# A change to a kernel

A Trainium2 kernel in raw Bass. Each change is traced through the code before it is run; then its result is given, and at the end why.

## The inputs

From the reference program:

~~~python
D_MODEL = 1024
BATCH = 1
SEQ = 1024
DEPTH = 1
CHUNK = 64
POOL_WIDTH = 1024
POOL_WINDOWS = (2, 4, 8, 16)
POOL_GROUPS = len(POOL_WINDOWS)
POOL_GROUP_WIDTH = POOL_WIDTH // POOL_GROUPS
HGRN_WIDTH = 1024
HGRN_EXPAND = 128
HGRN_HEADS = HGRN_WIDTH // HGRN_EXPAND
HGRN_HEAD_V = HGRN_WIDTH // HGRN_HEADS
MIX_WIDTH = POOL_WIDTH + HGRN_WIDTH
IN_WIDTH = 2 * POOL_WIDTH + 4 * HGRN_WIDTH
EPS = 1e-6
MIX_WIDTH_2 = D_MODEL
HEAD_DIM = 64
ATTN_WIDTH = MIX_WIDTH_2 // 2
ATTN_HEADS = ATTN_WIDTH // HEAD_DIM
SGU_WIDTH = MIX_WIDTH_2 - ATTN_WIDTH
SGU_GROUP_DIM = 64
SGU_GROUPS = SGU_WIDTH // SGU_GROUP_DIM
SGU_CHUNK = 128
DILATED_PATTERNS = ((128, 1), (512, 4), (2048, 16))
BLOCK_Q = 128
ROPE_THETA = 500000.0
ROT_DIM = HEAD_DIM // 4
ROT_HALF = ROT_DIM // 2
D_FF = ((8 * D_MODEL // 3 + 255) // 256) * 256
IN_PROJ_WIDTH = 3 * ATTN_WIDTH + 2 * SGU_WIDTH
RMS_EPS = 1e-6
LN_EPS = 1e-5
_drawn_inputs = setup_inputs
def setup_inputs(seed=0):
    out = dict(first_inputs(seed))
    for name, value in second_inputs(seed + 1).items():
        if name != "x":
            out[name + "_2"] = value
    return out
def setup_inputs(seed=0):
    import zlib
    import numpy as np
    out = dict(_drawn_inputs(seed))
    spreads = {}
    factors = {'ada_b': 3.178,
     'pool_scale': 12.975,
     'hgrn_norm_w': 10.055,
     'sgu_ln_gain_2': 6.401,
     'sgu_ln_bias_2': 35.819}
    for name, (base, spread) in spreads.items():
        noise = np.random.default_rng([zlib.crc32(name.encode()), seed]).standard_normal(out[name].shape)
        drawn = base * np.exp(spread * noise) if base else spread * noise
        out[name] = __import__('jax').numpy.asarray(drawn.astype(out[name].dtype))
    for name, factor in factors.items():
        out[name] = (out[name] * factor).astype(out[name].dtype)
    return out
~~~

## The kernel

This version passes the check below. Parts that the changes do not touch are left out, as marked.

~~~python
import math
from contextlib import ExitStack
import numpy as np
import concourse.bass as bass
import concourse.mybir as mybir
F32 = mybir.dt.float32
F32R = mybir.dt.float32r
I32 = mybir.dt.int32
ACT = mybir.ActivationFunctionType
ALU = mybir.AluOpType
AX = mybir.AxisListType
P = 128
D = 1024
S = 1024
KT = D // P
NT = S // P
HALF = 512
# ... lines 18 to 21 left out
NL = len(SPANS)
# ... lines 23 to 32 left out
D_FF = 2816
FT = D_FF // P
# ... lines 35 to 54 left out
U_DOWN = U_OUT2
RAW = 4
PRODUCTS = ["A11", "S2", "S1", "S3", "A22", "A12", "S4"]
FIRST_PRODUCTS = ["A11", "A12", "S2", "S1", "S3", "A22", "S4"]
NPR = len(PRODUCTS)
OUT = {name: a + 1 for a, name in enumerate(("U2", "U3", "C22", "U4", "C21", "C11", "C12"))}
READ_BY = {"S2": "U2", "S1": "U4", "S3": "U3", "A22": "C21", "A12": "C11", "S4": "C12"}
W_SLOT = {"A11": 0, "S2": 1, "S1": 2, "A12": 3, "S3": 4, "A22": 5, "S4": 6}
X_OF = {"A11": "B11", "S2": "T2", "S1": "T1", "S3": "T3", "A22": "T4", "A12": "B21", "S4": "B22"}
BANK_OF = {name: b for b, name in enumerate(FIRST_PRODUCTS)}
DOWN = ["P1", "P2", "P6", "P7", "P5", "P4", "P3"]
DJ = FT // 2
# ... lines 67 to 73 stand in the diff
D_P7, D_P6 = 18, 21
D_SUM = {}
for _n in range(D_P7, D_P6 + DJ):
# ... lines 77 to 82 left out
OJ = 8
ON = NPR * OJ
# ... lines 85 to 88 left out
T_GROUPS = OJ // 2
# ... lines 90 to 92 left out
S0_BASE, SPAT_BASE, FREQ_BASE = 4 * T_GROUPS, 64 * T_GROUPS, 64 * T_GROUPS
# ... lines 94 to 97 left out
YB0 = ON - O_TAIL + 4
QJ = 4
QN = NPR * QJ
# ... lines 101 to 111 stand in the diff
    return HI0 + (n + 1 + 4 * of_b if n < 4 else 2 * n + 1 + of_b)
def down_steps():
    return [(n, DOWN[n // DJ], n % DJ) for n in range(DN)]
TASKS = 11
SPAN_TASK = [4, 5, 7, 8, 9]
# ... lines 117 to 124 left out
M_NORM, M_LN, M_SGU, M_ATT = 0, 7, 8, 9
M_RES = [1, 10, 16]
T_BASE = [0, 2 * KT, 4 * KT, 5 * KT, 6 * KT]
# ... lines 128 to 131 left out
def program(nc, ap):
    ctx = ExitStack()
    with ctx:
# ... lines 135 to 140 left out
        h_lo = sb("h_lo", [P, KT, S], F32R)
        h_lo_at = nc.sbuf_base - KT * S * 4
        w_raw = sb("w_raw", [P, RAW, 1024])
        w_raw_at = nc.sbuf_base - RAW * 1024 * 4
        w_hi = sb("w_hi", [P, 2, 1024], F32R)
        w_hi_at = nc.sbuf_base - 2 * 1024 * 4
        w_lo = sb("w_lo", [P, 2, 1024], F32R)
        w_lo_at = nc.sbuf_base - 2 * 1024 * 4
        arena = sb("arena", [P, 27 * PAGE])
        arena_at = nc.sbuf_base - 27 * PAGE * 4
        ident = sb("ident", [P, P])
        ones = sb("ones", [P, P])
# ... lines 153 to 156 left out
        def rounded_pages(name, i, n):
            return nc.alloc_sbuf_tensor_at(name, [P, n * PAGE], F32R, offset=arena_at + i * PAGE * 4)
        t4_hi, t3_lo, t3_hi, t1_lo, t4_lo, t1_hi = [
# ... lines 160 to 162 left out
        def page(i, n=1):
            return arena[:, i * PAGE:(i + n) * PAGE]
# ... lines 165 to 181 left out
        rstd = st[:, 80:88]
# ... lines 183 to 219 left out
        ob = {"B11": spare[:, :, HALF:], "B12": spare_lo[:, :, HALF:], "B22": spare_lo[:, :, 0:HALF], "B21": spare[:, :, 0:HALF]}
        ob.update({"T2": ob["B11"], "T4": ob["B11"], "T3": ob["B12"], "T1": ob["B12"]})
        O_A = {"P1": "A11", "P7": "S3", "P6": "A11", "P5": "A21", "P4": "A22", "P3": "A22", "P2": "A12"}
        oa_ring = nc.alloc_sbuf_tensor_at("oa_ring", [P, RAW * 1024], F32R, offset=w_raw_at).rearrange("p (s e c) -> p s e c", e=2, c=HALF)
        oa_last = rounded_pages("oa_last", 0, 8).rearrange("p (i e h c) -> p i e h c", e=2, h=2, c=HALF)
# ... lines 225 to 241 stand in the diff
            if j < 2:
                return [x[:, j, kk * HALF:(kk + 1) * HALF] for x in (w_hi, w_lo)]
            return [oa_last[:, 2 * (j - 2) + kk, e, 0, :] for e in range(2)]
        def out_b(n):
            return [x[:, n % 4 // 2, n % 2 * HALF:(n % 2 + 1) * HALF] for x in (w_hi, w_lo)]
# ... lines 247 to 255 left out
        att_o = q_b
        POST_ROW = page(24)
        ROW_F = page(26)
        c11, c12, c21, c22 = [
# ... lines 260 to 264 left out
        b_tile = {"B21": [b21[:, j, :] for j in range(DJ)], "B12": [b12[:, j, :] for j in range(DJ)], "B22": b22,
                  "B11": [w_raw[:, j // 2, (j % 2) * HALF:(j % 2 + 1) * HALF] for j in range(8)]
                  + [b21[:, 11, :], b12[:, 11, :], page(2)[:, HALF:]]}
        a_ring = [halves(19, 1)[:, 0, :], halves(19, 1)[:, 1, :], halves(23, 1)[:, 0, :], halves(23, 1)[:, 1, :]]
        XB, XA = tiles(10, 4), tiles(4, 4)
        as_raw = {name: halves(24, 2)[:, a, :] for a, name in enumerate(("S1", "S2", "S3", "S4"))}
        def four(x):
            return x.rearrange("p a c -> p (a c)").rearrange("p (k c) -> p k c", c=HALF)
        x_hi = {"T2": four(h_hi[:, 0:2, :]), "B22": four(h_hi[:, 2:4, :]), "B11": four(h_hi[:, 4:6, :]),
                "B21": four(h_hi[:, 6:8, :]), "T1": t1_hi, "T3": t3_hi, "T4": t4_hi}
# ... lines 275 to 286 stand in the diff
            return x[:, 0:HALF] if name[2] == "1" else x[:, HALF:]
        p1_of, silu_of, u2_of, u3_of = [[page((23, 16)[par] if a < 2 else (2, 17)[par])[:, (a % 2) * HALF:(a % 2 + 1) * HALF]
# ... lines 289 to 294 left out
        raw_in = [sem(f"raw_in{i}") for i in range(RAW)]
# ... lines 296 to 303 left out
        ss_done, ms_done, sqrt_done, rstd_done = sem("ss_done"), sem("ms_done"), sem("sqrt_done"), sem("rstd_done")
        xn_done, tr_full, hi_done, lo_tmp, lo_done = (sem("xn_done"), sem("tr_full"), sem("hi_done"),
# ... lines 306 to 334 left out
        out_sent, mixn_done = sem("out_sent"), sem("mixn_done")
        spilled_a = sem("spilled_a")
        s0_done, s_done_w, gw_round, gw_hi, gw_ready, gp_done = (sem("s0_done"), sem("s_done_w"), sem("gw_round"),
                                                                 sem("gw_hi"), sem("gw_ready"), sem("gp_done"))
# ... lines 339 to 342 left out
        a_in, a_ready = [sem(f"a_in{j}") for j in range(4)], sem("a_ready")
        b_in = [(s_, 32) for s_ in ada_in] + [(bias_in, 16), (freq_in, FREQ_BASE + 16)]
        b22_taken, t_sum, t_rounded = sem("b22_taken"), sem("t_sum"), sem("t_rounded")
        x_ready = {"T1": sem("t1_ready"), "T2": sem("t2_ready"), "T3": sem("t3_ready"), "T4": sem("t4_ready"),
                   "B22": sem("b22_ready")}
        ln2_done = sem("ln2_done")
        o_step, o_hi, oa_lo, ob_lo, o_ssum, o_tsum, o_sums, o_p1 = (yb_full, sp_hi, sp_lo, v_done, kd_done, pg_done, pd_done, gsig_done)
# ... lines 350 to 369 left out
        def _(sp):
# ... lines 371 to 471 left out
            sp.wait_ge(tr_full, T_BASE[3] + 4)
            for t in T_ORDER[:4]:
                load_x(t)
            def load_pair(i, par):
                load(2 * par, slot_fm(2 * par), gate_fm[i])
                load(2 * par + 1, slot_fm(2 * par + 1), up_fm[i])
            def raw_free(i):
                sp.wait_ge(gw_ready, NPR * i + 6)
# ... lines 480 to 487 left out
            def even_stores(j):
# ... lines 489 to 492 left out
                for a, (name, x) in enumerate((("P5", "S1"), ("P6", "S2"), ("P3", "S4"))):
                    sp.wait_ge(as_done, 4 * j + (2 + a))
                    store(name, j, as_raw[x], even_sent)
            def load_a(n):
                sp.dma_start(a_ring[n % 4], act_op[n // DJ, n % DJ]).then_inc(a_in[n % 4], 16)
# ... lines 498 to 509 stand in the diff
            raw_free(1)
            load_pair(3, 1)
# ... lines 512 to 524 left out
            for s in range(4):
                if s % 2 == 0:
                    sp.wait_ge(s_done_w, 4 * (FT - 2 + s // 2))
# ... lines 528 to 533 left out
            for n in range(4, 6):
                sp.wait_ge(a_ready, n - 3)
                load_a(n)
            even_stores(DJ - 1)
            sp.wait_ge(gp_done, GP0)
            sp.wait_ge(sums_out, OUT0)
            for j in range(8, DJ):
                sp.dma_start(b_tile["B11"][j], down_b[0][0][:, j, :]).then_inc(b_in[0][0], 16)
# ... lines 542 to 566 left out
        def _(pool):
            unit_scale = ones[:].rearrange("p (a n) -> p a n", a=1).to_broadcast([P, KT, P])
            def split(u, s, landed, after, by_act=0):
                c = s % 2
                raw = w_raw[:, s, :]
# ... lines 572 to 598 left out
            def a_sum(name, j):
                A11, A12, A21, A22 = [o_raw[x][j] for x in ("A11", "A12", "A21", "A22")]
# ... lines 601 to 618 left out
            for n, name, j in out_steps():
                pool.wait_ge(o_hi, 2 * n + 2)
                hi, lo = out_b(n)
# ... lines 622 to 632 left out
            for s in range(4):
                pool.wait_ge(o_hi, 2 * ON + 2 * s + 2)
                for kk in range(2):
                    hi, lo = in2_first(s, kk)
# ... lines 637 to 643 left out
            def q_sum(name, j):
                A11, A12, A21, A22, S3 = [q_raw[x][:, j, :] for x in ("A11", "A12", "A21", "A22", "S3")]
                B11, B12, B22, B21, T2, T1 = [q_tile[x][:, j, :] for x in ("B11", "B12", "B22", "B21", "T2", "T1")]
# ... lines 647 to 651 left out
                elif name == "T1":
                    pool.wait_ge(o_ssum, Q_POOL0 + Q_POOL["T2"] + j + 1)
# ... lines 654 to 657 left out
                elif name == "S1":
                    pool.wait_ge(*raw_ready(j))
                    pool.wait_ge(o_ssum, Q_POOL0 + Q_POOL["S3"] + j + 1)
                    out, x, y, op = A21, A21, A22, ALU.add
                elif name == "T4":
                    pool.wait_ge(ob_lo, Q_BLO + j + 1)
# ... lines 664 to 670 stand in the diff
            for name in ("B12", "B22"):
                pool.wait_ge(*landed_q(name))
            for j in range(QJ):
                q_sum("T3", j)
            for name in ("B11", "B21"):
                pool.wait_ge(*landed_q(name))
            pool.wait_ge(sgu_full, SGU_G)
# ... lines 678 to 683 stand in the diff
                TT(lo, q_tile[Q_TILE[name]][:, j, :], hi.bitcast(F32), ALU.subtract).then_inc(ob_lo, 1)
                if n == 3:
                    for i in range(QJ):
                        q_sum("S3", i)
                if 4 <= n < 8:
# ... lines 689 to 719 stand in the diff
                    TT(x_lo[name][:, k, :], raw[:, k, :], x_hi[name][:, k, :].bitcast(F32), ALU.subtract).then_inc(x_ready[name], 1)
            for k in range(4):
                pool.wait_ge(t_rounded, 12 + k + 1)
                TT(x_lo["T4"][:, k, :], r21[:, k, :], x_hi["T4"][:, k, :].bitcast(F32), ALU.subtract).then_inc(x_ready["T4"], 1)
            def pair_lo(i, par):
                for q, name in enumerate(PRODUCTS):
                    hi, lo = w_slot(name)
                    pool.wait_ge(gw_hi, NPR * i + (q + 1 - NPR))
                    TT(lo, product_raw(name, par), hi.bitcast(F32), ALU.subtract).then_inc(gw_ready, 1)
            pair_lo(1, 1)
            with pool.Fori(1, FT // 2) as j:
                for par in range(2):
# ... lines 732 to 738 stand in the diff
            def fm_k(c, o, k, half):
                wh = w_hi[:, c, k * P:(k + 1) * P]
                wl = w_lo[:, c, k * P:(k + 1) * P]
                xh = h_hi[:, k, half * HALF:(half + 1) * HALF]
                xl = h_lo[:, k, half * HALF:(half + 1) * HALF]
# ... lines 744 to 753 left out
            def tm_rows(c, kk, k, t, start, stop):
                xh = h_hi[:, k, t * P:(t + 1) * P]
                xl = h_lo[:, k, t * P:(t + 1) * P]
                wh = w_hi[:, c, kk * HALF:(kk + 1) * HALF]
                wl = w_lo[:, c, kk * HALF:(kk + 1) * HALF]
# ... lines 759 to 957 left out
            def out_tile(n, j, t):
                at = slice(t * P, (t + 1) * P)
                ah, al = out_a(n)
                bh, bl = out_b(n)
# ... lines 962 to 994 left out
            def in2_unit(j, half):
                for kk in range(2):
                    wh, wl = in2_first(j, kk)
                    k = 2 * j + kk
                    for t in range(4 * half, 4 * half + 4):
                        xh, xl = h_hi[:, k, t * P:(t + 1) * P], h_lo[:, k, t * P:(t + 1) * P]
# ... lines 1001 to 1090 left out
            def q_transpose(k):
                for t in range(NT):
                    mm = pe.transpose(blocks128(two_banks(Q_SLOT[k]), t), (att_o, u_b)[k // 4][:, t, (k % 4) * P:(k % 4 + 1) * P], ident[:])
                mm.then_inc(tr_full, 1)
            def q_out(n, j, t):
                at = slice(t * P, (t + 1) * P)
                ah, al = q_a(n)
                bh, bl = q_b2(n)
                o = psum[:, 4 * (n // QJ % 2) + t, :]
                pe.matmul(o, ah[:, at], bh, start=(j == 0), stop=False)
# ... lines 1101 to 1107 stand in the diff
            pe.wait_ge(s_moved, N)
            q_transpose(5)
# ... lines 1110 to 1114 left out
            for n, name, j in q_steps():
                if n == 2:
                    pe.wait_ge(ao_done, 2 * NT)
                    pe.wait_ge(mixn_done, 2 * NT)
# ... lines 1119 to 1131 left out
                elif j == 0 and n > 2 * QJ:
                    pe.wait_ge(o_sums, Q_C0 + O_C[{3: "X", 4: "U3", 5: "U4", 6: "C21"}[n // QJ]] + 4)
# ... lines 1134 to 1138 left out
            for n in range(QN - O_TAIL, QN):
                q_operands(n)
            for t in range(4):
# ... lines 1142 to 1149 stand in the diff
                return pe.matmul(o, wl[:, at], xh, start=False, stop=(k == 3))
            def b_transpose(k):
                if k >= 2:
                    pe.wait_ge(x_ready["B22"], k - 1)
                for e in range(2):
# ... lines 1155 to 1157 left out
                    mm.then_inc(tr_full, 1)
            pe.wait_ge(xn_done, 2 * NT + 4)
            pe.wait_ge(o_sums, Q_C0 + O_C["C12"] + 4)
            transpose_half(4, 1, range(4))
            pe.wait_ge(o_sums, Q_C0 + O_C["C11"] + 1)
            pe.wait_ge(gw_ready, 1)
# ... lines 1164 to 1176 stand in the diff
            b_transpose(1)
            for q, name in enumerate(FIRST_PRODUCTS):
                if q < 2:
                    continue
                pe.wait_ge(gw_ready, q + 1)
                if name == "S3":
                    pe.wait_ge(x_ready["B22"], 4)
                for k in range(4):
                    if name == "S2" and k < 2:
                        b_transpose(k + 2)
                    pe.wait_ge(x_ready[X_OF[name]], k + 1)
                    mm = gu_k(name, k)
                mm.then_inc(gp_done, 1)
            def gu_pair(i):
                for q, name in enumerate(PRODUCTS):
                    pe.wait_ge(gw_ready, NPR * i + (q + 1))
                    if name == "A11":
                        pe.wait_ge(p1_done, i)
                    else:
                        pe.wait_ge(sums_out, NPR * i + (OUT[READ_BY[name]] - NPR))
                    for k in range(4):
                        mm = gu_k(name, k)
                    mm.then_inc(gp_done, 1)
            with pe.Fori(1, FT) as i:
                gu_pair(i)
            pe.wait_ge(p1_done, FT)
# ... lines 1203 to 1210 stand in the diff
                return pe.matmul(o, al, bh, start=False, stop=(j == DJ - 1))
            def operands(n):
                pe.wait_ge(a_ready, n + 1)
                pe.wait_ge(gw_ready, GW0 + n + 1)
            for n, name, j in down_steps():
# ... lines 1216 to 1219 left out
                    pe.wait_ge(sums_out, OUT0 + D_FREE[n // DJ])
                if n < DN - D_TAIL:
                    operands(n)
# ... lines 1223 to 1232 stand in the diff
        def _(act):
            A = act.activation
            def copy(out, in_):
                return A(out, in_, ACT.Copy)
# ... lines 1237 to 1243 left out
            def take_hi(n, mul=None, order=range(KT)):
                for a, k in enumerate(order):
                    act.wait_ge(tr_full, T_BASE[n] + a + 1)
                    src = two_banks(T_SLOTS[n][a % len(T_SLOTS[n])])
                    if mul is None:
                        copy(h_hi[:, k, :], src).then_inc(hi_done, 1)
                    else:
                        A(h_hi[:, k, :], src, ACT.Identity, scale=mul(k)).then_inc(hi_done, 1)
            def take_hi_half(n, half, mul):
                for k in range(KT):
                    act.wait_ge(tr_full, T_BASE[n] + KT * (1 - half) + k + 1)
                    A(h_hi[:, k, half * HALF:(half + 1) * HALF], psum[:, half_bank(n, half) + k % 4, :], ACT.Identity,
                      scale=mul(k)).then_inc(hi_done, 1)
# ... lines 1257 to 1439 left out
            def out_x(pair, e=0):
                x = (XO, XR)[e]
                for a, t in enumerate(PAIRS[pair]):
                    act.wait_ge(res_done, NT * e + 2 * pair + a + 1)
                    act.wait_ge(ss_done, (NT, 32)[e] + 2 * pair + a)
                    A(page(25), x[:, t, :], ACT.Square, accum_out=ss[:, t:t + 1]).then_inc(ss_done, 1)
                    act.dma_start(x_mid[e][t], x[:, t, :]).then_inc(spilled_a if e and pair < 2 else spilled[e], 16)
# ... lines 1447 to 1530 left out
            def pt_copy(n):
# ... lines 1532 to 1535 left out
                copy(probs_t[n % 2][:, 0:w], two_banks(2)[:, 0:w]).then_inc(pt_done, 1)
# ... lines 1537 to 1539 left out
            for n in range(N + 2):
# ... lines 1541 to 1552 left out
                if n >= N_SGU_NORM and n % 8 == 4 and (n - 12) // 8 < NT - 1:
                    for t in range(0 if n == N_SGU_NORM else (n - 12) // 8, (n - 12) // 8 + 1):
                        act.wait_ge(ao_done, 2 * t + 2)
                        mix_square(att_o, NT + t, t, t)
            act.wait_ge(ao_done, 2 * NT)
            mix_square(att_o, 2 * NT - 1, NT - 1, NT - 1)
            def q_raw_copy(k):
# ... lines 1560 to 1566 stand in the diff
                    act.wait_ge(o_ssum, Q_POOL0 + Q_POOL[x] + j + 1)
                elif name == "P6":
                    act.wait_ge(o_tsum, Q_DVE0 + j + 1)
                else:
                    act.wait_ge(*raw_ready(4 + j if name == "P1" else j))
                copy(q_a(n)[0], q_raw[{"P7": "S3", "P6": "A11", "P5": "A21", "P3": "A22"}.get(name, {"P1": "A11", "P4": "A22", "P2": "A12"}.get(name))][:, j, :]).then_inc(o_hi, 1)
            def q_hi_b(n, name, j):
                if n >= 4:
                    act.wait_ge(o_step, Q_STEP + n - 3)
                x = {"P7": "T3", "P6": "T2", "P5": "T1", "P4": "T4"}.get(name)
                if x is not None:
                    act.wait_ge(o_ssum, Q_POOL0 + Q_POOL[x] + j + 1)
# ... lines 1579 to 1584 stand in the diff
            q_raw_copy(4)
            q_hi_a(0, "P1", 0)
            q_raw_copy(6)
            q_hi_a(1, "P1", 1)
# ... lines 1589 to 1602 stand in the diff
                if 20 <= n < 24:
                    out_square("C22", n - 20, n - 20, 4 + n - 20, 1)
                if n in (24, 25):
# ... lines 1606 to 1618 left out
            out_square("C11", 0, 12, NT, 1)
            out_square("C11", 1, 13, NT + 1, 1)
# ... lines 1621 to 1636 stand in the diff
                return a_raw(name, par) if name[0] == "A" else s_raw[name]
            def round_next(i, par, name):
                if name == "A11":
                    for u in range(2):
                        act.wait_ge(raw_in[2 * (1 - par) + u], 8 * i + (16 * (U_DOWN // 4 + 1) + 8 * par))
                elif name[0] == "S":
                    act.wait_ge(s_done_w, 4 * i + {"S1": 1, "S2": 2, "S3": 3, "S4": 4}[name])
# ... lines 1644 to 1651 stand in the diff
                    act.wait_ge(s_done_w, WS0 + D_SUM[name, j])
                elif name == "P1" and j < 8:
                    act.wait_ge(raw_in[j // 2], 16 * (U_DOWN // 4 + FT // 2 + 1))
# ... lines 1655 to 1662 stand in the diff
                        for n in range(4):
                            round_a(n)
                        for n in range(3):
                            round_b(n)
                    act.wait_ge(gp_done, NPR * i + (q + 1))
                    if name == "A11":
                        if settled:
                            act.wait_ge(sums_out, NPR * i + (OUT["C11"] - 2 * NPR))
# ... lines 1671 to 1674 left out
                act.wait_ge(sums_out, NPR * i + OUT["C11"])
                A(silu_of[par], silu_of[par], ACT.Silu).then_inc(silu_a_done, 1)
                act.wait_ge(sums_out, NPR * i + OUT["C12"])
# ... lines 1678 to 1687 left out
            def square(y, t, col_, ready, i):
                act.wait_ge(sums_out, OUT0 + ready)
                act.wait_ge(ysq_done, 32 + i)
                A(h_lo[:, 7, 0:HALF], y[:, t, :], ACT.Square, accum_out=ss[:, col_:col_ + 1]).then_inc(ysq_done, 1)
# ... lines 1692 to 1712 left out
        def _(dve):
# ... lines 1714 to 1723 left out
            def take_lo(n, mul=None, order=range(KT)):
                for a, k in enumerate(order):
                    dve.wait_ge(hi_done, T_BASE[n] + a + 1)
                    src = two_banks(T_SLOTS[n][a % len(T_SLOTS[n])])
                    hi = h_hi[:, k, :].bitcast(F32)
# ... lines 1729 to 1732 left out
            def take_lo_half(n, half, mul):
                for k in range(KT):
                    dve.wait_ge(hi_done, T_BASE[n] + KT * (1 - half) + k + 1)
                    at = h_hi[:, k, half * HALF:(half + 1) * HALF].bitcast(F32)
# ... lines 1737 to 1877 left out
            def spans(h, gate, f):
                at = [(TASKS * h + SPAN_TASK[j], NL * h + j if j else h + 1) for j in range(NL)]
# ... lines 1880 to 1993 left out
            def out_lo(n, name, j):
                dve.wait_ge(o_hi, 2 * n + 1)
                hi, lo = out_a(n)
# ... lines 1997 to 2236 left out
            def q_lo(n, name, j):
                dve.wait_ge(o_hi, q_hi(n, False))
                hi, lo = q_a(n)
                x = {"P7": "S3", "P6": "A11", "P5": "A21", "P3": "A22", "P1": "A11", "P4": "A22", "P2": "A12"}[name]
                if name == "P1" and j % 2:
                    dve.wait_ge(*raw_ready(4 + j))
                TT(lo, q_raw[x][:, j, :], hi.bitcast(F32), ALU.subtract).then_inc(oa_lo, 1)
            def q_s2(j):
                dve.wait_ge(oa_lo, Q_ALO + j + 1)
                dve.wait_ge(o_ssum, Q_POOL0 + Q_POOL["S1"] + j + 1)
                TT(q_raw["A11"][:, j, :], q_raw["A21"][:, j, :], q_raw["A11"][:, j, :], ALU.subtract).then_inc(o_tsum, 1)
            def q_product(p, t):
                bank = psum[:, 4 * (p % 2) + t, :]
                c11_, c12_, c21_, c22_ = [o_c[x][:, t, :] for x in ("C11", "C12", "C21", "C22")]
                dve.wait_ge(o_step, Q_STEP + ((p + 1) * QJ if p < NPR - 1 else QN - O_TAIL + t + 1))
# ... lines 2252 to 2268 left out
            q_raw_copy(7)
            q_lo(0, "P1", 0)
# ... lines 2271 to 2277 stand in the diff
            q_raw_copy(1)
# ... lines 2279 to 2286 stand in the diff
                    q_product(1, n - 11)
                if n in (15, 16):
# ... lines 2289 to 2340 left out
            def sum_next(i, par, name):
                A11, A12, A21, A22 = [a_raw(x, 1 - par) for x in ("A11", "A12", "A21", "A22")]
                if name == "S1":
                    for u in range(2):
                        dve.wait_ge(raw_in[2 * (1 - par) + u], 8 * i + (16 * (U_DOWN // 4 + 1) + 8 * par))
# ... lines 2346 to 2350 left out
                dve.wait_ge(gw_ready, NPR * i + (order.index(name) + 1))
                x, y, op = {"S1": (A21, A22, ALU.add), "S2": (s_raw["S1"], A11, ALU.subtract),
                            "S3": (A21, A11, ALU.subtract), "S4": (A12, s_raw["S2"], ALU.subtract)}[name]
                TT(s_raw[name], x, y, op).then_inc(s_done_w, 1)
            def finish_b(i, par):
                act = act_of[par][:, 0:HALF]
                dve.wait_ge(silu_b_done, i + 1)
                dve.wait_ge(sums_out, NPR * i + OUT["C22"])
                TT(act, act, u2_of[par], ALU.mult).then_inc(act_b_done, 1)
            def act_sums(j, names):
                (A11, A21), (A12, A22) = [(x[:, HALF:], x[:, 0:HALF]) for x in act_of]
                for name in names:
                    dve.wait_ge({"S3": act_b_done, "S1": act_b_done, "S2": as_done, "S4": as_done}[name],
                                {"S3": 2 * j + 1, "S1": 2 * j + 2, "S2": 4 * j + 2, "S4": 4 * j + 3}[name])
                    if name in ("S3", "S1"):
                        dve.wait_ge(act_a_done, 2 * j + {"S3": 1, "S1": 2}[name])
                        dve.wait_ge({"S3": odd_sent, "S1": even_sent}[name], {"S3": 32, "S1": 80}[name] * j)
                    x, y, op = {"S3": (A21, A11, ALU.subtract), "S1": (A21, A22, ALU.add), "S2": (as_raw["S1"], A11, ALU.subtract),
                                "S4": (A12, as_raw["S2"], ALU.subtract)}[name]
# ... lines 2370 to 2376 stand in the diff
                p1, u2, u3 = p1_of[par], u2_of[par], u3_of[par]
                act_lo, act_hi = act_of[par][:, 0:HALF], act_of[par][:, HALF:]
                if sums:
                    sum_next(i, par, "S1")
# ... lines 2381 to 2390 left out
                TT(u2, bank("S2"), p1, ALU.add).then_inc(sums_out, 1)
# ... lines 2392 to 2394 left out
                dve.wait_ge(sums_out, NPR * i + OUT["U2"])
# ... lines 2396 to 2399 left out
                dve.wait_ge(sums_out, NPR * i + OUT["U3"])
                TT(act_lo, bank("S1"), u3, ALU.add).then_inc(sums_out, 1)
                TT(u2, bank("S1"), u2, ALU.add).then_inc(sums_out, 1)
# ... lines 2403 to 2427 left out
            def b_sum(name, j):
                B11, B12, B21, B22 = [b_tile[x][j] for x in ("B11", "B12", "B21", "B22")]
# ... lines 2430 to 2474 left out
            def token_out(i, t, x, y, n_cp):
                dve.wait_ge(sqrt_done, M_RES[2] + i + 1)
                dve.reciprocal(rstd[:, t:t + 1], ms[:, t:t + 1]).then_inc(rstd_done, 1)
                dve.wait_ge(rstd_done, M_RES[2] + i + 1)
                dve.wait_ge(x_in[t], 16 * 4)
                dve.wait_ge(ycp_done, n_cp)
                for half in range(2):
                    w = STT(x[:, half * HALF:(half + 1) * HALF], y[half], rstd[:, t:t + 1], x[:, half * HALF:(half + 1) * HALF], ALU.mult, ALU.add)
                w.then_inc(res_done, 1)
            dve.wait_ge(row_in, 64)
            for n, name, j in down_steps():
# ... lines 2486 to 2509 left out
                t = n - 70
                if 0 <= t < 4:
# ... lines 2512 to 2519 stand in the diff
                dve.wait_ge(sums_out, OUT0 + D_OUT["C12"] + t + 1)
                TT(y2, c12[:, t, :], ROW_F[:, HALF:D], ALU.mult).then_inc(ycp_done, 1)
                token_ms(4 + t, 4 + t, 12 + t, 13 + t)
                token_out(4 + t, 4 + t, XA[:, t, :], (c11[:, t, :], y2), 32 + 12 + t + 1)
# ... lines 2524 to 2562 left out
~~~

## The check

Each version is built for the chip and then run in the instruction-level simulator with its race detector on. The run must end, and the outputs must be finite and agree with the reference within bounds. A version can fail by a data race, a semaphore race, a deadlock, NaN or inf, wrong values, a read of memory that it has not written, or a refusal by the build. The simulator fills memory that was never written with NaN and refuses most reads of bytes that still belong to an earlier tile.

## Change 1, to the kernel above

~~~diff
--- before.py
+++ after.py
@@ -67,7 +67,8 @@
 DN = NPR * DJ
 D_TILE = {"P1": "B11", "P2": "B21", "P6": "B11", "P7": "B12", "P5": "B12", "P4": "B21", "P3": "B22"}
 D_OP = {name: a for a, name in enumerate(DOWN)}
-D_TAIL = 3
+D_TAIL = 5
+D_OWN = (DN - 4, DN - 3)
 GP0, GW0, OUT0, WS0, HI0 = NPR * FT, NPR * FT, NPR * FT, 4 * (FT - 1), NPR * (FT - 1)
 D_OUT = {"p1": 0, "C11": 4, "U2": 8, "U3": 12, "C22": 16, "C21": 24, "C12": 28}
 D_FREE = {2: 4, 3: 8, 4: 12, 5: 16, 6: 24}
@@ -101,11 +102,22 @@
 Q_STEP, Q_HI, Q_ALO, Q_BLO, Q_POOL0, Q_DVE0, Q_C0, Q_P10 = (YB0, 2 * ON + 8, ON, O_BASE + ON, O_BASE + 4 * OJ, O_BASE,
                                                         O_BASE + 32, O_BASE + 4)
 Q_POOL = {"T3": 0, "T2": QJ, "T1": 2 * QJ, "S3": 3 * QJ, "S1": 4 * QJ, "T4": 5 * QJ, "S4": 6 * QJ}
+Q_AHEAD, Q_LAST = 12, QN - QJ
 Q_FIRST = {(0, True): 1, (1, True): 2, (0, False): 3, (1, False): 4, (2, True): 5, (2, False): 6, (3, True): 7, (3, False): 8}
 def q_steps():
     return [(n, O_PRODUCTS[n // QJ], n % QJ) for n in range(QN)]
 def q_hi(n, of_b):
-    return Q_HI + (Q_FIRST[n, of_b] if n < 4 else 2 * n + 1 + of_b)
+    if n < 4:
+        return Q_HI + Q_FIRST[n, of_b]
+    if n < Q_AHEAD - 1:
+        return Q_HI + 2 * n + 1 + of_b
+    if n < Q_LAST:
+        return Q_HI + 2 * n + 1 + of_b + min(n - Q_AHEAD + 1, QJ)
+    return Q_HI + (2 * Q_LAST + QJ + 1 + n - Q_LAST if of_b else 2 * Q_AHEAD + 1 + 3 * (n - Q_LAST))
+def q_lo_at(n):
+    if n >= Q_LAST:
+        return ON + Q_AHEAD + 2 + 2 * (n - Q_LAST)
+    return ON + n + 1 + min(max(n - Q_AHEAD, 0), QJ)
 def out_steps():
     return [(n, O_PRODUCTS[n // OJ], n % OJ) for n in range(ON)]
 def hi_count(n, of_b):
@@ -225,17 +237,18 @@
         def out_a(n):
             return [oa_ring[:, n % 4, e, :] if n < ON - 4 else oa_last[:, n % 4, e, 1, :] for e in range(2)]
         quarter = lambda x: x.rearrange("p a (b c) -> p (a b) c", c=HALF)
-        q_tile = {"B11": quarter(w_raw[:, 0:2, :]), "B12": quarter(w_raw[:, 2:4, :]), "T2": page(0, 2).rearrange("p (j c) -> p j c", c=HALF), "T1": page(2, 2).rearrange("p (j c) -> p j c", c=HALF)}
+        q_tile = {"B11": quarter(w_raw[:, 2:4, :]), "B12": quarter(w_raw[:, 0:2, :]), "T2": page(0, 2).rearrange("p (j c) -> p j c", c=HALF), "T1": page(2, 2).rearrange("p (j c) -> p j c", c=HALF)}
         for name, at in (("B22", w_hi_at), ("B21", w_lo_at)):
             q_tile[name] = nc.alloc_sbuf_tensor_at("q_" + name, [P, 2048], F32, offset=at).rearrange("p (j c) -> p j c", c=HALF)
         Q_TILE = {"P1": "B11", "P7": "B12", "P6": "T2", "P5": "T1", "P4": "B11", "P3": "B22", "P2": "B21"}
         q_raw = {"A11": spare[:, 4:8, 0:HALF], "A21": spare[:, 4:8, HALF:], "A12": spare[:, 0:4, 0:HALF], "A22": spare[:, 0:4, HALF:],
                  "S3": page(20, 2).rearrange("p (j c) -> p j c", c=HALF)}
         qa_ring = rounded_pages("qa_ring", 8, 4).rearrange("p (s e c) -> p s e c", e=2, c=HALF)
-        qa_last = rounded_pages("qa_last", 12, 2).rearrange("p (s e c) -> p s e c", e=2, c=HALF)
+        first_w = rounded_pages("first_w", 12, 2).rearrange("p (s e c) -> p s e c", e=2, c=HALF)
         def q_a(n):
-            x = qa_ring[:, n % 4] if n < QN - 2 else qa_last[:, n - (QN - 2)]
-            return [x[:, e, :] for e in range(2)]
+            if n >= Q_LAST:
+                return [h_lo[:, 4 + n - Q_LAST, e * HALF:(e + 1) * HALF] for e in range(2)]
+            return [qa_ring[:, n % 4, e, :] for e in range(2)]
         def q_b2(n):
             return [h_lo[:, n % 4, e * HALF:(e + 1) * HALF] for e in range(2)]
         def in2_first(j, kk):
@@ -275,12 +288,29 @@
         x_lo = {"T2": four(h_lo[:, 0:2, :]), "B22": four(h_lo[:, 2:4, :]), "B11": four(h_lo[:, 4:6, :]),
                 "B21": four(h_lo[:, 6:8, :]), "T1": t1_lo, "T3": t3_lo, "T4": t4_lo}
         da_hi, da_lo = four(h_hi[:, 0:2, :]), four(h_lo[:, 0:2, :])
+        def down_slot(n):
+            return n % 4 if n < D_OWN[0] else (n - 2) % 4
+        def down_a(n):
+            if n in D_OWN:
+                return [(t1_lo[:, e, :], oa_ring[:, e, 1, :])[D_OWN.index(n)] for e in range(2)]
+            return [x[:, down_slot(n), :] for x in (da_hi, da_lo)]
+        def down_w(n):
+            if n in D_OWN:
+                return [(t1_lo[:, 2 + e, :], oa_ring[:, 2 + e, 1, :])[D_OWN.index(n)] for e in range(2)]
+            q = down_slot(n)
+            return [x[:, q // 2, q % 2 * HALF:(q % 2 + 1) * HALF] for x in (w_hi, w_lo)]
+        def down_free(n):
+            return GP0 + (n - 3 if n < D_OWN[0] else n - 5)
         r22, r11, r21, t2_raw = [page(i, 2).rearrange("p (k c) -> p k c", c=HALF) for i in (4, 8, 10, 24)]
         def w_slot(name):
             q = W_SLOT[name]
             if q < 4:
                 return [x[:, q // 2, (q % 2) * HALF:(q % 2 + 1) * HALF] for x in (w_hi, w_lo)]
             return gw_more[:, q - 4, 0, :], gw_more[:, q - 4, 1, :]
+        def first_slot(name):
+            if name in ("A11", "A12"):
+                return [first_w[:, int(name[2]) - 1, e, :] for e in range(2)]
+            return w_slot(name)
         s_raw = {name: page(14 + a // 2)[:, (a % 2) * HALF:(a % 2 + 1) * HALF] for a, name in enumerate(("S1", "S2", "S3", "S4"))}
         def a_raw(name, par):
             x = w_raw[:, 2 * par + (name[1] == "2"), :]
@@ -498,12 +528,12 @@
             def load_b(c, dst, e, n, j0, j1):
                 sp.dma_start(dst, down_b[e][n][:, j0:j1, :]).then_inc(b_in[c][0], 16)
             sp.wait_ge(o_step, Q_STEP + 2 * QJ)
-            load_pair(1, 1)
+            load_pair(0, 0)
             sp.wait_ge(o_step, Q_STEP + 4 * QJ)
             for t in T_ORDER[4:]:
                 load_x(t)
             sp.wait_ge(o_step, Q_STEP + 5 * QJ)
-            load_pair(0, 0)
+            load_pair(1, 1)
             raw_free(0)
             load_pair(2, 0)
             sp.wait_ge(s_done_w, 4)
@@ -664,7 +694,7 @@
                     pool.wait_ge(o_ssum, Q_POOL0 + Q_POOL["T1"] + j + 1)
                     out, x, y, op = B11, T2, B21, ALU.subtract
                 else:
-                    pool.wait_ge(oa_lo, Q_ALO + 4 * QJ + j + 1)
+                    pool.wait_ge(oa_lo, q_lo_at(4 * QJ + j))
                     pool.wait_ge(o_tsum, Q_DVE0 + j + 1)
                     out, x, y, op = A22, A12, A11, ALU.subtract
                 TT(out, x, y, op).then_inc(o_ssum, 1)
@@ -678,6 +708,12 @@
             for name in ("T2", "T1"):
                 for j in range(QJ):
                     q_sum(name, j)
+            def product_raw(name, par):
+                return a_raw(name, par) if name[0] == "A" else s_raw[name]
+            def first_lo(q):
+                hi, lo = first_slot(FIRST_PRODUCTS[q])
+                pool.wait_ge(gw_round, q + 1)
+                TT(lo, product_raw(FIRST_PRODUCTS[q], 0), hi.bitcast(F32), ALU.subtract).then_inc(gw_ready, 1)
             for n, name, j in q_steps():
                 pool.wait_ge(o_hi, q_hi(n, True))
                 hi, lo = q_b2(n)
@@ -689,31 +725,23 @@
                     q_sum("S1", n - 4)
                 if 8 <= n < 12:
                     q_sum("T4", n - 8)
+                if n in (15, 16):
+                    first_lo(n - 15)
                 if 18 <= n < 22:
                     q_sum("S4", n - 18)
             for s in range(2):
                 pool.wait_ge(raw_in[s], 16 * (U_DOWN // 4 + 1))
             pool.wait_ge(tr_full, T_BASE[4])
+            pool.wait_ge(xn_done, 2 * NT + 4)
             A11, A12, A21, A22 = [a_raw(name, 0) for name in ("A11", "A12", "A21", "A22")]
             TT(s_raw["S1"], A21, A22, ALU.add).then_inc(s0_done, 1)
-            TT(s_raw["S3"], A21, A11, ALU.subtract).then_inc(s0_done, 1)
             pool.wait_ge(s0_done, S0_BASE + 1)
             TT(s_raw["S2"], s_raw["S1"], A11, ALU.subtract).then_inc(s0_done, 1)
+            TT(s_raw["S3"], A21, A11, ALU.subtract).then_inc(s0_done, 1)
             pool.wait_ge(s0_done, S0_BASE + 3)
             TT(s_raw["S4"], A12, s_raw["S2"], ALU.subtract).then_inc(s0_done, 1)
-            pool.wait_ge(s0_done, S0_BASE + 4)
-            def product_raw(name, par):
-                return a_raw(name, par) if name[0] == "A" else s_raw[name]
-            pool.wait_ge(ob_lo, Q_BLO + QN)
-            half_scale = ones[:].rearrange("p (a n) -> p a n", a=1).to_broadcast([P, 4, P])
-            for q, name in enumerate(FIRST_PRODUCTS):
-                if q == 4:
-                    pool.wait_ge(tr_full, T_BASE[4] + KT)
-                hi, lo = w_slot(name)
-                raw = product_raw(name, 0)
-                TT(hi.rearrange("p (a n) -> p a n", n=P), raw.rearrange("p (a n) -> p a n", n=P), half_scale, ALU.mult).then_inc(gw_round, 1)
-                pool.wait_ge(gw_round, q + 1)
-                TT(lo, raw, hi.bitcast(F32), ALU.subtract).then_inc(gw_ready, 1)
+            for q in range(2, NPR):
+                first_lo(q)
             for k in range(4):
                 for a, name, raw in ((2, "T2", t2_raw), (1, "T1", r11), (3, "T3", r22)):
                     pool.wait_ge(t_rounded, 3 * k + a)
@@ -732,7 +760,7 @@
                     pair_lo(2 * j + par, par)
             for n, name, j in down_steps():
                 pool.wait_ge(gw_hi, hi_count(n, True))
-                hi, lo = [x[:, n % 4 // 2, n % 2 * HALF:(n % 2 + 1) * HALF] for x in (w_hi, w_lo)]
+                hi, lo = down_w(n)
                 TT(lo, b_tile[D_TILE[name]][j], hi.bitcast(F32), ALU.subtract).then_inc(gw_ready, 1)
         @block.tensor
         def _(pe):
@@ -1101,7 +1129,7 @@
                 pe.matmul(o, ah[:, at], bl, start=False, stop=False)
                 return pe.matmul(o, al[:, at], bh, start=False, stop=(j == QJ - 1))
             def q_operands(n):
-                pe.wait_ge(oa_lo, Q_ALO + n + 1)
+                pe.wait_ge(oa_lo, q_lo_at(n))
                 pe.wait_ge(ob_lo, Q_BLO + n + 1)
             pe.wait_ge(mixn_done, NT)
             q_transpose(4)
@@ -1142,8 +1170,8 @@
                 for n in range(QN - O_TAIL, QN):
                     mm = q_out(n, n % QJ, t)
                 mm.then_inc(o_step, 1)
-            def gu_k(name, k):
-                (wh, wl), xh, xl = w_slot(name), x_hi[X_OF[name]][:, k, :], x_lo[X_OF[name]][:, k, :]
+            def gu_k(name, k, slot=w_slot):
+                (wh, wl), xh, xl = slot(name), x_hi[X_OF[name]][:, k, :], x_lo[X_OF[name]][:, k, :]
                 o, at = psum[:, BANK_OF[name], :], slice(k * P, (k + 1) * P)
                 pe.matmul(o, wh[:, at], xh, start=(k == 0), stop=False)
                 pe.matmul(o, wh[:, at], xl, start=False, stop=False)
@@ -1164,13 +1192,13 @@
             for k in range(4):
                 transpose_half(4, 1, [k + 4])
                 taken(T_BASE[4] + k + 1)
-                mm = gu_k("A11", k)
+                mm = gu_k("A11", k, first_slot)
             mm.then_inc(gp_done, 1)
             pe.wait_ge(gw_ready, 2)
             pe.wait_ge(o_sums, Q_C0 + O_C["C11"] + 4)
             for k in range(4):
                 taken(T_BASE[4] + 4 + k + 1)
-                mm = gu_k("A12", k)
+                mm = gu_k("A12", k, first_slot)
             mm.then_inc(gp_done, 1)
             pe.wait_ge(xn_done, 3 * NT)
             b_transpose(0)
@@ -1203,8 +1231,8 @@
             pe.wait_ge(sums_out, NPR * (FT - 1) + OUT["C11"])
             def down_tile(n, j, bank, t):
                 at = slice(t * P, (t + 1) * P)
-                ah, al = [x[:, n % 4, at] for x in (da_hi, da_lo)]
-                bh, bl = [x[:, n % 4 // 2, n % 2 * HALF:(n % 2 + 1) * HALF] for x in (w_hi, w_lo)]
+                (ah, al), (bh, bl) = down_a(n), down_w(n)
+                ah, al = ah[:, at], al[:, at]
                 o = psum[:, bank + t, :]
                 pe.matmul(o, ah, bh, start=(j == 0), stop=False)
                 pe.matmul(o, ah, bl, start=False, stop=False)
@@ -1223,10 +1251,10 @@
                     for t in range(4):
                         mm = down_tile(n, j, bank, t)
                     mm.then_inc(gp_done, 1)
-            for n in range(DN - D_TAIL, DN):
-                operands(n)
             for t in range(4):
                 for n in range(DN - D_TAIL, DN):
+                    if t == 0:
+                        operands(n)
                     mm = down_tile(n, n % DJ, 4 * (n // DJ % 2), t)
                 mm.then_inc(gp_done, 1)
         @block.scalar
@@ -1560,7 +1588,7 @@
                 act.wait_ge(tr_full, T_BASE[3] + Q_ORDER.index(k) + 1)
                 A(spare[:, k, :], two_banks(Q_SLOT[k]), ACT.Identity, scale=cols[:, VROW["attn_out_norm_2"] + k:VROW["attn_out_norm_2"] + k + 1]).then_inc(hi_done, 2)
             def q_hi_a(n, name, j):
-                if n >= 4:
+                if 4 <= n < Q_LAST:
                     act.wait_ge(o_step, Q_STEP + n - 3)
                 x = {"P7": "S3", "P5": "S1", "P3": "S4"}.get(name)
                 if x is not None:
@@ -1579,6 +1607,19 @@
                 else:
                     act.wait_ge(*landed_q(Q_TILE[name]))
                 copy(q_b2(n)[0], q_tile[Q_TILE[name]][:, j, :]).then_inc(o_hi, 1)
+            def first_hi(q):
+                name = FIRST_PRODUCTS[q]
+                if name[0] == "A":
+                    act.wait_ge(raw_in[int(name[1] == "2")], 16 * (U_DOWN // 4 + 1))
+                else:
+                    act.wait_ge(s0_done, S0_BASE + {"S1": 1, "S2": 2, "S3": 3, "S4": 4}[name])
+                if q < 2:
+                    act.wait_ge(tr_full, T_BASE[4])
+                else:
+                    act.wait_ge(ob_lo, Q_BLO + QN)
+                if W_SLOT[name] >= 4:
+                    act.wait_ge(tr_full, T_BASE[4] + KT)
+                copy(first_slot(name)[0], a_raw(name, 0) if name[0] == "A" else s_raw[name]).then_inc(gw_round, 1)
             act.dma_start(POST_ROW, ap["post_mix_norm_2"][0].partition_broadcast(P)).then_inc(row_in, 16)
             q_hi_b(0, "P1", 0)
             q_hi_b(1, "P1", 1)
@@ -1589,14 +1630,22 @@
             root(M_ATT)
             q_hi_b(2, "P1", 2)
             q_hi_a(2, "P1", 2)
+            act.wait_ge(rstd_done, M_ATT + 1)
+            for t in range(NT // 2, NT):
+                A(att_o[:, t, :], att_o[:, t, :], ACT.Identity, scale=rstd[:, t:t + 1]).then_inc(mixn_done, 1)
             q_hi_b(3, "P1", 3)
             q_hi_a(3, "P1", 3)
             q_raw_copy(0)
             q_raw_copy(2)
             for n, name, j in q_steps():
+                if 4 <= n < Q_LAST:
+                    q_hi_a(n, name, j)
                 if n >= 4:
-                    q_hi_a(n, name, j)
                     q_hi_b(n, name, j)
+                if 0 <= n - (Q_AHEAD - 1) < QJ:
+                    q_hi_a(Q_LAST + n - (Q_AHEAD - 1), "P2", n - (Q_AHEAD - 1))
+                if n in (14, 15):
+                    first_hi(n - 14)
                 if 7 <= n < 11:
                     act.wait_ge(o_step, Q_STEP + QJ)
                     copy(o_c["C11"][:, n - 7, :], psum[:, n - 7, :]).then_inc(o_p1, 1)
@@ -1621,16 +1670,20 @@
             take_b11(mul, range(0, 2))
             out_root(3, 1)
             take_b11(mul, range(2, 4))
+            out_x(2, 1)
             out_square("C11", 2, 14, NT + 2, 1)
             out_square("C11", 3, 15, NT + 3, 1)
             take_b11(mul, range(4, 6))
-            out_x(2, 1)
+            first_hi(2)
+            first_hi(3)
             out_root(4, 1)
             out_xn(4, 2, 1)
             take_b11(mul, range(6, KT))
             out_x(3, 1)
             out_root(5, 1)
             out_xn(5, 3, 1)
+            for q in range(4, NPR):
+                first_hi(q)
             take_b22(mul)
             act.dma_start(ROW_F, ap["post_ffn_norm_2"][0].partition_broadcast(P)).then_inc(row_in, 16)
             def product_raw(name, par):
@@ -1644,8 +1697,9 @@
                 copy(w_slot(name)[0], product_raw(name, 1 - par)).then_inc(gw_hi, 1)
             def round_a(n):
                 act.wait_ge(a_in[n % 4], 16 * (n // 4 + 1))
-                act.wait_ge(gp_done, NPR * (FT - 1) + 2 if n < 4 else GP0 + n - 3)
-                copy(da_hi[:, n % 4, :], a_ring[n % 4]).then_inc(gw_hi, 1)
+                if n not in D_OWN:
+                    act.wait_ge(gp_done, NPR * (FT - 1) + 2 if n < 4 else down_free(n))
+                copy(down_a(n)[0], a_ring[n % 4]).then_inc(gw_hi, 1)
             def round_b(n):
                 name, j = DOWN[n // DJ], n % DJ
                 if (name, j) in D_SUM:
@@ -1655,8 +1709,9 @@
                 elif name != "P3":
                     c = 0 if name == "P1" or j < 4 else 1
                     act.wait_ge(b_in[c][0], b_in[c][1] + 16 * (5, 4)[c])
-                act.wait_ge(gp_done, NPR * (FT - 1) + (1, 2, 3, 6)[n] if n < 4 else GP0 + n - 3)
-                copy(w_hi[:, n % 4 // 2, n % 2 * HALF:(n % 2 + 1) * HALF], b_tile[D_TILE[name]][j]).then_inc(gw_hi, 1)
+                if n not in D_OWN:
+                    act.wait_ge(gp_done, NPR * (FT - 1) + (1, 2, 3, 6)[n] if n < 4 else down_free(n))
+                copy(down_w(n)[0], b_tile[D_TILE[name]][j]).then_inc(gw_hi, 1)
             def gu_pair(i, par, order, then, settled, ahead=False):
                 for q, name in enumerate(order):
                     if ahead and q == 5:
@@ -2271,7 +2326,7 @@
             q_lo(1, "P1", 1)
             dve.wait_ge(ss_done, 16 + 2 * NT)
             stats(M_ATT, ss[:, 0:NT], ATT, EPS)
-            for t in range(NT):
+            for t in range(NT // 2):
                 TS(att_o[:, t, :], att_o[:, t, :], rstd[:, t:t + 1], None, ALU.mult).then_inc(mixn_done, 1)
             q_lo(2, "P1", 2)
             q_lo(3, "P1", 3)
@@ -2279,8 +2334,10 @@
             q_raw_copy(3)
             dve.wait_ge(row_in, 48)
             for n, name, j in q_steps():
-                if n >= 4:
+                if 4 <= n < Q_LAST:
                     q_lo(n, name, j)
+                if 0 <= n - Q_AHEAD < QJ:
+                    q_lo(Q_LAST + n - Q_AHEAD, "P2", n - Q_AHEAD)
                 if 5 <= n < 9:
                     q_s2(n - 5)
                 if 11 <= n < 15:
@@ -2370,7 +2427,7 @@
                     TT(as_raw[name], x, y, op).then_inc(as_done, 1)
             def low_a(n):
                 dve.wait_ge(gw_hi, hi_count(n, False))
-                TT(da_lo[:, n % 4, :], a_ring[n % 4], da_hi[:, n % 4, :].bitcast(F32), ALU.subtract).then_inc(a_ready, 1)
+                TT(down_a(n)[1], a_ring[n % 4], down_a(n)[0].bitcast(F32), ALU.subtract).then_inc(a_ready, 1)
             def gu_pair(i, par, j, order=PRODUCTS, before=True, sums=True, sent=True, ahead=False):
                 bank = lambda name: psum[:, BANK_OF[name], :]
                 done = lambda name: dve.wait_ge(gp_done, NPR * i + (order.index(name) + 1))
@@ -2512,8 +2569,10 @@
                     token_ms(t, t, t, 9 + t)
                     by_row(c21, t, 0, 8 + t)
                 t = n - 71
-                if 0 <= t < 4:
+                if 0 <= t < 2:
                     token_out(t, t, XB[:, t, :], (c21[:, t, :], c22[:, t, :]), 32 + 8 + t + 1)
+            for t in (2, 3):
+                token_out(t, t, XB[:, t, :], (c21[:, t, :], c22[:, t, :]), 32 + 8 + t + 1)
             for t in range(4):
                 out_sum(NPR - 1, t)
                 y2 = w_raw[:, t, 0:HALF]
~~~

### Trace

1. Hunks in order.
 - `D_TAIL` 3→5, `D_OWN`=(73,74) with `DN`=77.
 - `Q_AHEAD`=12 and `Q_LAST`=24; `q_hi` is rewritten and `q_lo_at` is new (`o_hi`, `oa_lo` indices).
 - `q_tile` B11 and B12 swap halves of `w_raw`. `first_w` takes pages 12-13 in place of `qa_last`. `q_a(24..27)` moves to `h_lo[:,4..7]`.
 - `down_slot/down_a/down_w/down_free` and `first_slot` are new.
 - `load_pair(0,0)` and `load_pair(1,1)` trade places.
 - Pool: the S4 wait uses `q_lo_at`; `first_lo(0,1)` run at n=15,16; the S sums are reordered behind `xn_done`; the first rounding leaves Pool.
 - PE: `q_operands`, `gu_k` slots, `down_tile`, and `operands` inside the tail.
 - ACT: `first_hi`, half of the `mixn_done` scaling, early P2 `q_hi_a`, `out_x(2,1)` moved earlier, `round_a/round_b`.
 - DVE: half of the scaling, early P2 `q_lo`, `low_a`, and `token_out` 2 and 3 moved behind the loop.

2. Do the `o_hi` numbers match the new issue order? The first four steps give 8. n=4 gives a=9, b=10, as `2*n+1+of_b` says. n=11 gives a=23, b=24, then early 24 is 25, and `2*Q_AHEAD+1` is 25. n=12 gives a=26, b=27, early 25 is 28, which equals 25+3. n=14 gives 32, 33, 34. n=15: a is 31+4=35. n=23 gives 51, 52. n=24 gives only b: 48+4+1=53. n=27 gives 56, which is 2*QN. All match.

3. `oa_lo`: DVE issues q_lo(0..11) as 1..12, then 12→13, 24→14, 13→15, 25→16, 14→17, 26→18, 15→19, 27→20, 16→21. `q_lo_at(12)`=13, `q_lo_at(24)`=14, `q_lo_at(13)`=15, `q_lo_at(27)`=20 and `q_lo_at(16)`=21, above `ON`. Pool's S4 overwrites A22 after `q_lo_at(4*QJ + j)`, the low half of P4, which read A22. Early P2 reads A12, and no printed sum writes it (S2 writes A11, S1 A21, S4 A22).

4. Are `h_lo[:,4..7]` free when step 24 is written at n=11? `q_hi_a(24)` skips the `o_step` wait, but on the same ACT queue `q_hi_a(11)` has passed `o_step >= Q_STEP+8`. PE matmuls complete in program order (Trainium skill, TensorE page), so `in2_unit`'s reads of `h_lo[:,k]` are over. The next writers are the B11 and B21 halves, which follow transposes that PE issues after the Q tail. `q_b2` uses rows 0..3 only. Whether an omitted scratch line uses rows 4..7 cannot be seen.

5. Does the `w_raw` swap free its slots in time? P7 reads the B12 place at n=4..7, so slots 0-1 are free at `Q_STEP + 2*QJ`, where `load_pair(0,0)` now stands. P4 reads T4 in the B11 place at n=16..19, so slots 2-3 are free at `5*QJ`, where `load_pair(1,1)` stands. T4 reads T2 and B21 and writes B11. Pair 0 then lands early enough for n=14. The initial load waits of B11 and B12 are left out.

6. First products. `first_hi(0)` waits `raw_in[0]` and `tr_full T_BASE[4]`=48, the end of the Q transposes, which PE issues around step 2. Its predecessor already needed `Q_STEP+11`, so no cycle forms. A11 and A12 are both halves of `w_raw[:,0]`, so `raw_in[0]` is the right one for both. Pool's `first_lo(0)` at n=15 waits `gw_round` 1, from ACT n=14. PE waits `gw_ready` 1 and 2 and reads `first_slot`, the same names as written. `first_w` is F32R, as the matmul operands beside it are.

7. S sums: S1→1, S2→2, S3→3, S4→4 past `S0_BASE`. `first_hi` waits 2 for S2, 1 for S1, 3 for S3, 4 for S4. The removed Pool wait for `S0_BASE + 4` is replaced by these, then `gw_round`. The removed `ob_lo Q_BLO+QN` reappears in `first_hi` for q≥2; it protects `w_hi/w_lo`, which hold B22 and B21. The removed `tr_full T_BASE[4]+KT` reappears for slots 4 and above. Each old wait has a successor.

8. Can ACT and Pool block each other? `first_hi(2)` needs Pool's S2, which needs `xn_done 2*NT+4`. PE needs that same value before the transposes that feed `take_b11(mul, range(0, 2))`, which ACT issues earlier. That value therefore does not depend on `first_hi(2)`. `first_hi(4..6)` need all eight `T_BASE[4]` transposes; these sit in the A11 loop, where PE needs `taken` halves that ACT has issued by then and `gw_ready` 1 from step 6. Closed.

9. `out_x(2,1)` now precedes squares 2 and 3 and `take_b11(4..5)`. It waits `res_done` NT+5 and NT+6. Could DVE need a later ACT step first? Old code put `out_root(3,1)` before `out_x(2,1)`, and it still does; `out_root(4,1)` follows both squares in either order. DVE's interleaving of residual and low halves is left out. This is a possible deadlock with no printed line that shows it.

10. `mixn_done`: DVE and ACT add four each. ACT's come after `rstd_done M_ATT+1`, which is after DVE's statistics, and PE's use of `att_o` waits `2*NT`, the sum of all increments. PE's earlier `NT` wait concerns `u_b`; ACT's four rest on a DVE statistic that comes behind the SGU norm, though the lines of the first eight increments are left out. Rows 4..7 and 0..3 are disjoint.

11. Down tail, n=72..76. Slots: 72→0, 73 and 74 own, 75→1, 76→2, all distinct. `down_free(75)`=`GP0+70` means step 69, the last user of slot 1, is done; 76 waits `GP0+71`, step 70, slot 2. PE counts 72 single steps (0..71) before the tail, so these values are reached without the tail. All five tail steps belong to the last product (66..76), in one set of banks, with `stop` at j=10.

12. Are the own places free? The second halves of `w_raw` held odd B11 tiles, used by P1 and P6, steps 0..32, and read later by `b_sum` for P5 and P4, before step 55. ACT's `round_b(72)` has waited `GP0+69`. The later `y2 = w_raw[:, t, 0:HALF]` uses first halves, so it is disjoint. `t1_lo` was last a T1 operand in the gate products. A later tenant of its pages would be on an omitted line; `b12` and `b21` finish by step 65, also covered by `GP0+69`.

13. The moved `token_out` 2 and 3: the old order was token_ms(3), by_row, token_out(2) at n=73, then token_out(3) at n=74. The new order keeps these relative to each other, and `32 + 8 + t + 1` stays right. DVE can reach `low_a` of the tail without waiting on ACT roots. The final sums' `gp_done` index is not printed; a formula in `D_TAIL` follows it.

14. Weighing: every count that can be run by hand agrees, and each removed wait has a printed successor. The riskiest access is early P2 into `h_lo[:,4..7]`, closed by `act.wait_ge(o_step, Q_STEP + n - 3)` at n=11 plus PE order. What remains open is the omitted DVE order around `out_x(2,1)` and hidden tenants of `t1_lo` and pages 12-13. The forecast is a pass.

Verdict before the run: it passes the check (chance of passing: 71 in 100).

### Result

The version passed the check.

## Why change 1 passed

A near version failed with a data race:

~~~text
RaceCondition: Single-core race (core 0)
READ(arena) without proper synchronization with prior op WRITE(arena) which is Pool instruction #304, but this READ is only synchronized with Pool instructions through #299.
Prior Instruction I-1296 :  PL TensorTensor wait:S[xn_done]>=20 out=[dt.float32@arena_set+14336:[[27648, 128], [1, 512]]] in=[dt.float32@w_raw_set+1024:[[4096, 128], [1, 512]], dt.float32@w_raw_set+1536:[[4096, 128], [1, 512]]] op=AluOpType.add  update:S[s0_done]++1
[cut]
~~~

From that version to this one:

~~~diff
--- before.py
+++ after.py
@@ -736,8 +736,8 @@
             A11, A12, A21, A22 = [a_raw(name, 0) for name in ("A11", "A12", "A21", "A22")]
             TT(s_raw["S1"], A21, A22, ALU.add).then_inc(s0_done, 1)
-            pool.wait_ge(s0_done, 1)
+            pool.wait_ge(s0_done, S0_BASE + 1)
             TT(s_raw["S2"], s_raw["S1"], A11, ALU.subtract).then_inc(s0_done, 1)
             TT(s_raw["S3"], A21, A11, ALU.subtract).then_inc(s0_done, 1)
-            pool.wait_ge(s0_done, 3)
+            pool.wait_ge(s0_done, S0_BASE + 3)
             TT(s_raw["S4"], A12, s_raw["S2"], ALU.subtract).then_inc(s0_done, 1)
             for q in range(2, NPR):
@@ -1613,5 +1613,5 @@
                     act.wait_ge(raw_in[int(name[1] == "2")], 16 * (U_DOWN // 4 + 1))
                 else:
-                    act.wait_ge(s0_done, {"S1": 1, "S2": 2, "S3": 3, "S4": 4}[name])
+                    act.wait_ge(s0_done, S0_BASE + {"S1": 1, "S2": 2, "S3": 3, "S4": 4}[name])
                 if q < 2:
                     act.wait_ge(tr_full, T_BASE[4])
@@ -1671,18 +1671,18 @@
             out_root(3, 1)
             take_b11(mul, range(2, 4))
-            first_hi(2)
-            first_hi(3)
+            out_x(2, 1)
             out_square("C11", 2, 14, NT + 2, 1)
             out_square("C11", 3, 15, NT + 3, 1)
             take_b11(mul, range(4, 6))
-            out_x(2, 1)
+            first_hi(2)
+            first_hi(3)
             out_root(4, 1)
             out_xn(4, 2, 1)
             take_b11(mul, range(6, KT))
-            for q in range(4, NPR):
-                first_hi(q)
             out_x(3, 1)
             out_root(5, 1)
             out_xn(5, 3, 1)
+            for q in range(4, NPR):
+                first_hi(q)
             take_b22(mul)
             act.dma_start(ROW_F, ap["post_ffn_norm_2"][0].partition_broadcast(P)).then_inc(row_in, 16)
~~~

The easiest place to break was the base of `s0_done`. The near version waited on 1, 3 and a bare `{"S1": 1, ...}`; this version adds `S0_BASE`, which is `4 * T_GROUPS`, and `T_GROUPS` is `OJ // 2`, so 16. That offset suggests the semaphore already stands at 16 when this phase starts; the earlier increments are on left-out lines. If so, bare waits of 1 to 4 are met at once and order nothing.

The message fits. Its prior op is a Pool add, `wait:S[xn_done]>=20`, with two `w_raw` inputs and `update:S[s0_done]++1`: the S1 sum. 20 is `2 * NT + 4`. The later arena read, unnamed in the printed part, was ordered with Pool only through #299, before #304. It is likely `first_hi`'s copy of an S sum on ACT, or Pool's own S2 read of `s_raw["S1"]`.

The lines that now hold it are `pool.wait_ge(s0_done, S0_BASE + 1)`, `S0_BASE + 3` and `act.wait_ge(s0_done, S0_BASE + {"S1": 1, ...}[name])`. The map fits the new order S1, S2, S3, S4; the two middle sums come from one Pool queue, and S4's wait covers both.

The near diff also moves `first_hi(2)` to `first_hi(6)` later in ACT's order. The message does not say what the old order would have done: not run alone.

On a chip. No chip run of this version is shown, and a pass in the simulator leaves that open.

The trace in hindsight. The forecast was right. Step 7 decided it: it recounts S1 to S4 as 1 to 4 past `S0_BASE`, pairs them with the `first_hi` waits, and finds a successor for each removed wait, though it never says why the base matters. Step 8 is false in "these sit in the A11 loop": `transpose_half(4, 1, range(4))` issues the first four of the eight before that loop, and the loop issues only the other four; its conclusion stands. Step 12 is loose in "odd B11 tiles, used by P1 and P6, steps 0..32": `DOWN` is P1, P2, P6, so with `DJ` 11 those are steps 0..10 and 22..32; steps 11..21 are P2 and read B21. The wait on `GP0+69` still covers both ranges. Step 13 overstates that DVE reaches `low_a` of the tail "without waiting on ACT roots": `token_out` 0 and 1 stay in the loop at n=71 and 72 and wait on `sqrt_done`; only the waits of 2 and 3 moved behind it. Steps 4, 9, 10, 12 and 13 leaned on left-out lines; the pass settles in the simulator the doubts about `out_x(2,1)`, `t1_lo` and pages 12-13.

To carry over. When sums are reordered and their reader moves to another engine under a reused counting semaphore, check that every wait carries the count left by earlier phases and that its offset follows the new issue order.
